# A change to a kernel

A Trainium2 kernel in raw Bass. Each change is traced through the code before it is run; then its result is given, and at the end why.

## The inputs

From the reference program:

~~~python
D_MODEL = 1024
BATCH = 1
SEQ = 512
DEPTH = 2
DEC_BATCH = 8
DEC_SEQ = 1
PAST_LEN = 2048
PAGE_SIZE = 128
N_MIXERS = 2
N_GMLP = (DEPTH + 1) // 2
N_ATT = DEPTH // 2
CHUNK = 128
GMLP_WIDTH = 2 * D_MODEL
GMLP_GROUPS = 8
GMLP_GROUP_DIM = GMLP_WIDTH // GMLP_GROUPS
N_HEADS = 16
HEAD_DIM = D_MODEL // N_HEADS
N_KV_HEADS = 4
GROUP = N_HEADS // N_KV_HEADS
IDX_HEADS = 8
IDX_DIM = 64
TOPK_MAX = 256
Q_BLOCK = 128
ROPE_THETA = 10000.0
IDX_SCALE = (IDX_DIM ** -0.5) * (IDX_HEADS ** -0.5)
ATT_SIZES = (N_HEADS * HEAD_DIM, N_KV_HEADS * HEAD_DIM, N_KV_HEADS * HEAD_DIM,
             IDX_HEADS * IDX_DIM, IDX_DIM, IDX_HEADS)
ATT_PROJ = sum(ATT_SIZES)
PEER_HEADS = 8
N_KEYS = 128
N_EXPERTS = N_KEYS * N_KEYS
PEER_TOPK = 16
PEER_KEY_DIM = 256
PEER_HALF = PEER_KEY_DIM // 2
PEER_BLOCK = 128
EPS = 1e-6
kernel_name = "gmlp_dsa_peer_hybrid_step"
~~~

The reference program's inputs, by name, type and shape:

~~~text
x_prompt: float32 [1, 512, 1024]
x_sample: float32 [8, 1, 1024]
cache_k: float32 [1, 160, 128, 4, 64]
cache_v: float32 [1, 160, 128, 4, 64]
cache_idx_k: float32 [1, 160, 128, 64]
page_table: int32 [8, 16]
norm_mix_g: float32 [2, 1024]
norm_ffn_g: float32 [2, 1024]
gmlp_w_in: float32 [1, 1024, 4096]
gmlp_v_g: float32 [1, 2048]
gmlp_w_s: float32 [1, 8, 128, 128]
gmlp_b_s: float32 [1, 8, 128]
gmlp_w_out: float32 [1, 2048, 1024]
att_w_in: float32 [1, 1024, 2120]
att_q_norm_g: float32 [1, 64]
att_k_norm_g: float32 [1, 64]
att_idx_k_norm_g: float32 [1, 64]
att_w_out: float32 [1, 1024, 1024]
peer_w_q: float32 [2, 1024, 2048]
peer_sub_k1: float32 [2, 128, 128]
peer_sub_k2: float32 [2, 128, 128]
peer_u: float32 [2, 16384, 1024]
peer_v: float32 [2, 16384, 1024]
~~~

## The kernel

This version passes the check below. Parts that the changes do not touch are left out, as marked.

~~~python
import math
from contextlib import ExitStack
import numpy as np
import concourse.bass as bass
from concourse import mybir
F32 = mybir.dt.float32
F32R = mybir.dt.float32r
BF16 = mybir.dt.bfloat16
U32 = mybir.dt.uint32
I32 = mybir.dt.int32
ALU = mybir.AluOpType
ACT = mybir.ActivationFunctionType
AX = mybir.AxisListType.X
P = 128
D = 1024
KC = D // P
TP, TS = 512, 8
T = TP + TS
HT = T // 2
NB = 5
BLOCK = [(b * P, P) for b in range(4)] + [(TP, TS)]
EPS = 1e-6
WIDTH = 2 * D
VT = WIDTH // P
GROUPS = 8
NHEAD, NKV, HD, IH = 16, 4, 64, 8
PH, NK, TOPK = 8, 128, 16
HTN = 2 * PH
SLOTS = PH * TOPK
TG = 16
NG = (T + TG - 1) // TG
CHUNKS = [(NG + 1) // 2, NG // 2]
TW = NG * TG
GRP = 8
LOW = -3.0e38
PHASES = [("v_in", VT), ("u_in", VT), ("w_out", VT), ("q0", HTN), ("s0", NK), ("y0", NK),
          ("att", 20), ("ao", 8), ("q1", HTN), ("s1", NK), ("y1", NK)]
BASE = {}
N_SLABS = 0
for _name, _n in PHASES:
    BASE[_name] = N_SLABS
    N_SLABS += _n
LEN = dict(PHASES)
DVE_TILES = {}
# ... lines 45 to 48 left out
ACT_TILES = {"s0": 0, "s1": NK}
class Count:
    def __init__(self):
        self.at = 0
    def up(self, by=1):
        self.at = self.at + by
        return by
OUTS = {"yT": (P, KC, T), "chunk_v": (TS, WIDTH), "kT": (HD, NKV, T), "vT": (P, 2, T), "kiT": (HD, T)}
TILES = [("ki", 0), ("wi", 0)] + [("qi", j) for j in range(4)] + [("k", j) for j in range(NKV)] + [
    ("v", j) for j in range(2)] + [("q", j) for j in range(8)]
NORMED = {"ki": 2, "k": 1, "q": 0}
ROPED = {"ki", "k", "q", "qi"}
PAST, PAGES, NPOOL = 2048, 16, 160
SK = PAST + 1
UNIT = 4
NU = PAGES // UNIT
UK = UNIT * P
IDX_SCALE = (HD ** -0.5) * (IH ** -0.5)
KEEP_P, KEEP_S = 128, 256
OUT = -1.0e30
def build(nc, a, outs, layers=2):
    LAST_L = layers - 1
    stop_slab = N_SLABS if layers == 2 else BASE["att"]
    es = ExitStack()
    with es:
        def sem(name):
            return es.enter_context(nc.semaphore(name))
        START = 16512
        def at(name, shape, dt, offset):
            assert offset + int(np.prod(shape[1:])) * mybir.dt.size(dt) <= 212800, (name, offset)
            return nc.alloc_sbuf_tensor_at(name, shape, dt, offset=START + offset)
        place = [0]
        def sb(name, shape, dt=F32):
            t = at(name, shape, dt, place[0])
            place[0] += (int(np.prod(shape[1:])) * mybir.dt.size(dt) + 31) // 32 * 32
            return t
# ... lines 85 to 101 left out
        def region(start=None):
            p = [top if start is None else start]
            def take(name, shape, dt=F32):
                t = at(name, shape, dt, p[0])
                p[0] += (int(np.prod(shape[1:])) * mybir.dt.size(dt) + 31) // 32 * 32
                take.end = p[0]
                return t
            take.end = p[0]
            return take
# ... lines 111 to 133 left out
        gelu = take("gelu", [P, 2, T])
# ... lines 135 to 154 left out
        HG = TG // 2
# ... lines 156 to 158 left out
        gout = [take(f"gout{r}", [P, P, TG]) for r in range(2)]
# ... lines 160 to 223 left out
        acc = es.enter_context(nc.psum_tensor("acc", [P, 2, 2, 512], F32))
        misc = es.enter_context(nc.psum_tensor("misc", [P, 4, 512], F32))
        act_d = [nc.dram_tensor(f"act_d{l}", [NK, P, T], F32).ap() for l in range(2)]
        gate_d = [nc.dram_tensor(f"gate_d{l}", [NG, P, NK, TG], F32).ap() for l in range(2)]
        raw_loaded = [sem(f"raw_loaded{r}") for r in range(4)]
        hi_done, lo_done, slab_done = sem("hi_done"), sem("lo_done"), sem("slab_done")
        acc_free_dve, acc_free_act = sem("acc_free_dve"), sem("acc_free_act")
        loaded = sem("loaded")
        sq_done, sumsq_done, ms_done = sem("sq_done"), sem("sumsq_done"), sem("ms_done")
# ... lines 233 to 236 left out
        vrstd_done, vnorm_done = sem("vrstd_done"), sem("vnorm_done")
# ... lines 238 to 246 left out
        hot2_done, hot_done, hot_low_done, gate_mm = sem("hot2_done"), sem("hot_done"), sem("hot_low_done"), sem("gate_mm")
        gate_taken = sem("gate_taken")
        gate_stored = [sem(f"gate_stored{r}") for r in range(2)]
        gelu_done = sem("gelu_done")
        act_stored = [sem(f"act_stored{r}") for r in range(2)]
        group_loaded = [sem(f"group_loaded{r}") for r in range(2)]
        y_mult, y_hi_done, y_lo_done = sem("y_mult"), sem("y_hi_done"), sem("y_lo_done")
# ... lines 254 to 263 left out
        s_idx_done, s_relu_done = sem("s_idx_done"), sem("s_relu_done")
        s_score_done, s_score_taken = sem("s_score_done"), sem("s_score_taken")
        s_log_done, s_log_taken = sem("s_log_done"), sem("s_log_taken")
        log_done, log_taken, nmx_done = sem("log_done"), sem("log_taken"), sem("nmx_done")
        exp_done, ptr_done, pT_done, pv_done = sem("exp_done"), sem("ptr_done"), sem("pT_done"), sem("pv_done")
        o_done, oT_done, oT_hi, oT_lo = sem("o_done"), sem("oT_done"), sem("oT_hi"), sem("oT_lo")
        mask_ready, bias_done, bias_taken = sem("mask_ready"), sem("bias_done"), sem("bias_taken")
        s_top = sem("s_top")
        s_max_done, s_exp_done, s_prob_done = sem("s_max_done"), sem("s_exp_done"), sem("s_prob_done")
        s_ptr_done, s_pT_done = sem("s_ptr_done"), sem("s_pT_done")
        s_pv_done, oS_done = sem("s_pv_done"), sem("oS_done")
        kv_out = sem("kv_out")
        vout = sem("vout")
        block = es.enter_context(nc.Block())
        N_CONST = 11
        N_ATT = 11
        @block.sync
        def _(sp):
            def load(n, r):
                sp.dma_start(raw[r][:], a["slabs"][n].rearrange("p (c m) -> p c m", c=KC)).then_inc(
                    raw_loaded[r], 16)
            sp.dma_start(x[:], a["xT"]).then_inc(loaded, 16)
            for r in range(4):
                load(r, r)
            def loads(first, last):
                with sp.Fori(first // 4, last // 4, 1) as q:
                    for r in range(4):
                        sp.wait_ge(hi_done, q * 4 + (r - 3))
                        sp.wait_ge(lo_done, q * 4 + (r - 3))
                        load(q * 4 + r, r)
            def page(b, u, j):
                return sp.value_load(table[0:1, bass.ds(b * PAGES + u * UNIT + j, 1)], min_val=0, max_val=NPOOL - 1)
            loads(4, min(stop_slab, BASE["ao"] + 4))
            if layers == 2:
                sp.wait_ge(att_loaded, 16 * N_ATT)
                with sp.Fori(0, NU, 1) as u:
                    for b in range(TS):
                        r = b % 4
                        sp.wait_ge(unit_used, u * TS + (b + 1))
                        for j in range(UNIT):
                            sp.dma_start(unit[r][0:HD, 0, j * P:(j + 1) * P],
                                         a["cikT"][bass.ds(page(b, u, j), 1)].squeeze(0)).then_inc(unit_loaded[r], 16)
                with sp.Fori(0, NU, 1) as u:
                    for b in range(TS):
                        r = b % 4
                        sp.wait_ge(unit_used, u * TS + (NU * TS + b + 1))
                        for j in range(UNIT):
                            sp.dma_start(unit[r][:, :, j * P:(j + 1) * P],
                                         a["ckT"][bass.ds(page(b, u, j), 1)].squeeze(0)).then_inc(unit_loaded[r], 16)
                with sp.Fori(0, TS, 1) as b:
                    for u in range(NU):
                        sp.wait_ge(unit_used, b * NU + (2 * NU * TS + u + 1))
                        for j in range(UNIT):
                            sp.dma_start(unit[u][:].rearrange("p a (b f) -> p (a b) f", f=2 * P)[:, j, :],
                                         a["cv"][bass.ds(page(b, u, j), 1)].squeeze(0)).then_inc(unit_loaded[u], 16)
                loads(BASE["ao"] + 4, N_SLABS)
        @block.tensor
        def _(pe):
            def slab(n, r, par, m_hi, m_lo, start=True, stop=True, free=None):
                pe.wait_ge(hi_done, n + 1)
                pe.wait_ge(lo_done, n + 1)
                if free is not None:
                    pe.wait_ge(*free)
                for c in range(KC):
                    for w, m in ((w_hi[r], m_hi), (w_hi[r], m_lo), (w_lo[r], m_hi)):
                        for half in range(2):
                            last = pe.matmul(acc[:, par, half, 0:HT], w[:, c, :],
                                             m(c)[:, half * HT:(half + 1) * HT],
                                             start=start and c == 0 and w is w_hi[r] and m is m_hi,
                                             stop=stop and c == KC - 1 and w is w_lo[r])
                last.then_inc(slab_done, 1)
            def norm(k):
                for c in range(KC):
                    pe.wait_ge(sq_done, k * KC + c + 1)
                    for half in range(2):
                        last = pe.matmul(misc[:, half, 0:HT], ones[:], sq[:, c, half * HT:(half + 1) * HT],
                                         start=c == 0, stop=c == KC - 1)
                last.then_inc(sumsq_done, 1)
                pe.wait_ge(h_lo_done, (k + 1) * KC)
            hh = lambda c: h_hi[:, c, :]
# ... lines 344 to 346 left out
            def turn_v_tile(n, par):
                for b, (t0, w) in enumerate(BLOCK):
                    last = pe.transpose(misc[0:w, 2 * par + b // 4, (b % 4) * P:(b % 4 + 1) * P],
                                        vT[:, par, t0:t0 + w], ident[:])
                last.then_inc(vtr_done, 1)
            def v_steps(n, first):
                for r in range(4):
                    slab(n + r, r % 2, r % 2, hh, hl, free=(acc_free_dve, n + r + 1))
                    if not (first and r == 0):
                        m = n + r - 1
                        pe.wait_ge(acc_free_dve, m + 3)
                        if not first or r >= 3:
                            pe.wait_ge(vtok_done, m - 1)
                        turn_v_tile(m, (r + 1) % 2)
            v_steps(0, True)
            with pe.Fori(4, VT, 4) as n:
                v_steps(n, False)
            pe.wait_ge(acc_free_dve, VT + 2)
            pe.wait_ge(vtok_done, VT - 2)
            turn_v_tile(VT - 1, 1)
            def mix(f):
                par = f % 2
                g = f // (VT // GROUPS)
                if f == 0:
                    pe.wait_ge(vnorm_done, NB)
                if f >= 2:
                    pe.wait_ge(mix_added, 2 * (f - 1))
                for b, (t0, w) in enumerate(BLOCK):
                    rhs = wsT[:, g, :] if b < 4 else wdiag[:, g, :]
                    last = pe.matmul(misc[:, 2 * par + b // 4, (b % 4) * P:(b % 4) * P + w],
                                     vtok[0:w, b, f * P:(f + 1) * P], rhs, start=True, stop=True)
                last.then_inc(mix_done, 1)
            for f in range(VT):
                n = BASE["u_in"] + f
                slab(n, n % 2, n % 2, hh, hl, free=(acc_free_dve, DVE_TILES["u_in"] + f + 1))
                if f >= 4:
# ... lines 383 to 385 left out
            pe.wait_ge(g_lo_done, VT)
            with pe.Fori(0, 8, 2) as m:
                for par in range(2):
                    for kh in range(2):
                        slab(m * 2 + (BASE["w_out"] + 2 * par + kh), kh, par,
                             lambda c: g_hi[:, kh * KC + c, :], lambda c: g_lo[:, kh * KC + c, :],
                             start=kh == 0, stop=kh == 1,
                             free=(acc_free_dve, m + (DVE_TILES["w_out"] + par + 1)) if kh == 0 else None)
            def linear(phase):
                with pe.Fori(0, LEN[phase], 4) as i:
                    for r in range(4):
                        slab(i + (BASE[phase] + r), r % 2, r % 2, hh, hl,
                             free=(acc_free_dve, i + (DVE_TILES[phase] + r + 1)))
            def peer(l):
                base = BASE[f"s{l}"]
                done = [0]
                def s_slab(i, k):
                    slab(i + (base + k), k % 2, k % 2, hh, hl, free=(acc_free_act, i + (ACT_TILES[f"s{l}"] + k + 1)))
                def s_only(count):
                    with pe.Fori(done[0], done[0] + count, 2) as i:
                        s_slab(i, 0)
                        s_slab(i, 1)
                    done[0] += count
                def gates(half, par):
                    pe.wait_ge(hot_done, half + 1)
                    pe.wait_ge(hot_low_done, half + 1)
                    for q in range(2):
                        pe.wait_ge(gate_taken, half * 2 + q + 1)
                        for j in range(4):
                            t = q * 4 + j
                            for k in range(3):
                                last = pe.matmul(misc[:, q, j * P:(j + 1) * P], hot1[par][:, t, :],
                                                 hot_gate[k][par][:, t, :], start=k == 0, stop=k == 2)
                        last.then_inc(gate_mm, 1)
                H0 = l * (2 * NG - 1)
                pe.wait_ge(acc_free_dve, DVE_TILES[f"q{l}"] + HTN + 2)
                pe.wait_ge(subk_loaded, 16 * (l + 1))
                for b, (t0, w) in enumerate(BLOCK):
                    B = l * NB + b
                    if b:
                        pe.wait_ge(gate_taken, 2 * (H0 + b * P // HG) + 2)
                        pe.wait_ge(slotT_done, B)
                    for j in range(4):
# ... lines 429 to 451 left out
                def y_group(j, par):
                    for c in range(GRP):
                        m_hi = lambda k: y_hi[par][:, k, :]
                        m_lo = lambda k: y_lo[par][:, k, :]
                        if c == 0:
                            pe.wait_ge(y_lo_done, j * GRP + (W0 + GRP))
                        slab(j * GRP + (base + c), c % 2, c % 2, m_hi, m_lo,
                             free=(acc_free_dve, j * GRP + (DVE_TILES[f"y{l}"] + c + 1)))
# ... lines 460 to 462 left out
            def attention():
# ... lines 464 to 494 left out
                for b in range(4):
                    pe.transpose(misc[:, 2, b * IH:(b + 1) * IH], wiT[0:IH, b * P:(b + 1) * P], ident[0:IH, 0:IH])
                pe.matmul(misc[0:HD, 3, 0:TS], sel8[:], wiT[0:IH, TP:T], start=True, stop=True).then_inc(prep_done, 1)
                for j in range(2):
                    for b, (t0, w) in enumerate(BLOCK):
# ... lines 500 to 550 left out
                def log_of(i):
                    b, h = divmod(i, NHEAD)
                    p0 = (h % 2) * HD
                    if i >= 2:
                        pe.wait_ge(log_taken, i - 1)
                    pe.matmul(acc[:, 0, i % 2, 0:(b + 1) * P], qA[p0:p0 + HD, h // 2, b * P:(b + 1) * P],
                              kT2[p0:p0 + HD, h // 4, 0:(b + 1) * P], start=True, stop=True).then_inc(log_done, 1)
                def turn(i):
                    b, h = divmod(i, NHEAD)
                    pe.wait_ge(exp_done, i + 1)
                    if i >= 2:
                        pe.wait_ge(pT_done, i - 1)
                    if h < 2 and b:
                        pe.wait_ge(oT_lo, 2 * b)
                    for k in range(b + 1):
                        last = pe.transpose(acc[:, 1, i % 2, k * P:(k + 1) * P], prob[i % 2][:, k * P:(k + 1) * P],
                                            ident[:])
                    last.then_inc(ptr_done, 1)
                def pv(i):
                    b, h = divmod(i, NHEAD)
                    pe.wait_ge(pT_done, i + 1)
                    if i >= 2:
                        pe.wait_ge(o_done, i - 1)
                    for k in range(b + 1):
                        last = pe.matmul(misc[:, i % 2, 0:HD], probT[i % 2][:, k, :],
                                         v_tok[:, k, (h // 4) * HD:(h // 4 + 1) * HD], start=k == 0, stop=k == b)
                    last.then_inc(pv_done, 1)
# ... lines 578 to 639 left out
        def _(act):
            step = Count()
            for par in range(2):
                act.sem_inc(act_stored[par], 16)
                act.sem_inc(gate_stored[par], 16)
            def split(q, r, first=False):
                act.wait_ge(raw_loaded[r], q * 16 + 16)
                if not first:
                    act.wait_ge(slab_done, q * 4 + (r - 1))
                act.activation(w_hi[r % 2][:], raw[r][:], ACT.Copy).then_inc(hi_done, 1)
            def ahead(q, r, last=False):
                if not last:
                    split(q + 1 if r == 3 else q, (r + 1) % 4)
            def norm(k, x_ready):
                for c in range(KC):
                    if x_ready is not None:
                        act.wait_ge(*x_ready(c))
                    act.activation(sq[:, c, :], x[:, c, :], ACT.Square).then_inc(sq_done, 1)
                act.wait_ge(ms_done, k + 1)
                act.activation(rms[:], ms[:], ACT.Sqrt).then_inc(rms_done, 1)
                for c in range(KC):
                    act.wait_ge(hf_done, k * KC + c + 1)
                    act.activation(h_hi[:, c, :], sq[:, c, :], ACT.Copy).then_inc(h_hi_done, 1)
# ... lines 663 to 677 left out
            def v_steps(q, first):
                for r in range(4):
                    ahead(q, r)
                    if not (first and r == 0):
                        m = q * 4 + (r - 1)
                        par = (r + 1) % 2
                        act.wait_ge(vtr_done, m + 1)
                        act.activation(vtok_tile(m, 0, 4), misc[:, 2 * par, :].rearrange("p (b f) -> p b f", b=4),
                                       ACT.Copy)
                        act.activation(vtok_tile(m, 4, 5), misc[0:TS, 2 * par + 1, 0:P].unsqueeze(1),
                                       ACT.Copy).then_inc(vtok_done, 1)
            def vtok_tile(m, b0, b1):
                f = m * P if isinstance(m, int) else m * P
                t = vtok[:, b0:b1, bass.ds(f, P)]
                return t if b0 == 0 else vtok[0:TS, b0:b1, bass.ds(f, P)]
            v_steps(0, True)
            with act.Fori(1, VT // 4, 1) as q:
                v_steps(q, False)
            act.wait_ge(vtr_done, VT)
# ... lines 697 to 707 left out
            for f in range(VT):
                n = BASE["u_in"] + f
                ahead(n // 4, n % 4)
            for f in range(VT):
                if f == 0:
                    act.wait_ge(vnorm_done, NB)
                    act.dma_start(outs["chunk_v"], vtok[0:TS, 4, :]).then_inc(vout, 16)
                    act.wait_ge(slab_done, BASE["w_out"])
                act.wait_ge(g_done, f + 1)
                act.activation(g_hi[:, f, :], u[:, f, :], ACT.Copy).then_inc(g_hi_done, 1)
            def plain(phase, last=False):
                q0 = BASE[phase] // 4
                with act.Fori(q0, q0 + LEN[phase] // 4, 1) as q:
                    for r in range(4):
                        ahead(q, r)
            plain("w_out")
            norm(1, lambda c: (acc_free_dve, DVE_TILES["w_out"] + c + 3))
            plain("q0")
            def peer(l):
                q0 = BASE[f"s{l}"] // 4
                B0 = BASE[f"s{l}"]
                done = [0]
                H0 = l * (2 * NG - 1)
                def s_step(q, r):
                    ahead(q + q0, r)
                    n = q * 4 + r
                    par = r % 2
                    act.wait_ge(slab_done, n + (B0 + 1))
                    act.wait_ge(act_stored[par], (q * 2 + (l * NK // 2 + r // 2 + 1)) * 16)
                    act.activation(gelu[:, par, :].rearrange("p (h t) -> p h t", h=2), acc[:, par, :, 0:HT],
                                   ACT.Gelu_apprx_tanh).then_inc(acc_free_act, 1)
                    act.wait_ge(acc_free_act, n + (l * NK + 3))
                    act.dma_start(act_d[l][n], gelu[:, par, :]).then_inc(act_stored[par], 16)
                def s_only(count):
                    with act.Fori(done[0] // 4, (done[0] + count) // 4, 1) as q:
                        for r in range(4):
                            s_step(q, r)
                    done[0] += count
                def take_gates(half, cpar, hpar, w=HG):
                    for q in range(2):
                        act.wait_ge(gate_mm, half * 2 + q + 1)
                        t0 = hpar * HG + q * 4
                        act.activation(gout[cpar][:, :, t0:t0 + 4].rearrange("p i t -> p t i"),
                                       misc[:, q, :].rearrange("p (t i) -> p t i", t=4),
                                       ACT.Copy).then_inc(gate_taken, 1)
                def store_gates(chunk, cpar, taken):
                    act.wait_ge(gate_taken, taken)
                    act.dma_start(gate_d[l][chunk], gout[cpar][:]).then_inc(gate_stored[cpar], 16)
                for b, (t0, w) in enumerate(BLOCK):
                    B = l * NB + b
                    for j in range(4):
                        act.wait_ge(score_done, 4 * B + j + 1)
                        act.activation(sc[0:w, 4 * j:4 * j + 4, :].rearrange("p k i -> p (k i)"),
                                       misc[0:w, j, :], ACT.Copy).then_inc(score_taken, 1)
                    s_only(8)
                    act.wait_ge(gate_exp_in, B + 1)
                    act.activation(route[0:w, 2], topd[0:w], ACT.Exp).then_inc(gate_exp_done, 1)
                    s_only(4)
                    act.wait_ge(routeT_done, B + 1)
                    act.activation(idxT[:, :, t0:t0 + w], misc[:, 2, 0:2 * P].rearrange("p (k t) -> p k t", k=2)[:, :, 0:w],
                                   ACT.Copy).then_inc(act_step, step.up())
                    act.activation(gateT[:, t0:t0 + w], misc[:, 2, 2 * P:2 * P + w], ACT.Copy).then_inc(
                        act_step, step.up())
                    act.wait_ge(act_step, step.at)
                    act.activation(gate_part[0][:, t0:t0 + w], gateT[:, t0:t0 + w], ACT.Copy).then_inc(slotT_done, 1)
                    if b < 4:
                        C0 = b * P // TG
                        q1 = done[0] // 4
                        with act.Fori(q1, q1 + P // HG // 4, 1) as q:
                            for r in range(4):
                                s_step(q, r)
                                chunk = q * 2 + (C0 - 2 * q1 + r // 2)
                                cpar = r // 2
                                if r % 2 == 0:
                                    act.wait_ge(gate_stored[cpar], (q + (C0 // 2 - q1 + 1 + l * CHUNKS[cpar])) * 16)
                                half = q * 4 + (C0 * 2 - 4 * q1 + r + H0)
                                take_gates(half, cpar, r % 2)
                                if r % 2:
                                    store_gates(chunk, cpar, half * 2 + 4)
                        done[0] += P // HG
                    else:
                        act.wait_ge(gate_stored[0], (NG // 2 + 1 + l * CHUNKS[0]) * 16)
                        take_gates(H0 + TP // HG, 0, 0)
                        store_gates(NG - 1, 0, 2 * (H0 + TP // HG) + 4)
                s_only(NK - done[0])
                J = NK // GRP
                W0 = l * NK
                def load_group(j, par):
                    act.dma_start(abuf[par][:, :, 0:T], act_d[l][bass.ds(j * GRP, GRP)].rearrange("i p t -> p i t")).then_inc(
                        group_loaded[par], 16)
                    act.dma_start(gbuf[par][:], gate_d[l][:, :, bass.ds(j * GRP, GRP), :].rearrange(
                        "n p i t -> p n i t")).then_inc(group_loaded[par], 16)
                def hi_part(j, c, par):
                    act.wait_ge(y_mult, j * GRP + (W0 + c + 1))
                    act.activation(y_hi[par][:, c, :], abuf[par][:, c, 0:T], ACT.Copy).then_inc(y_hi_done, 1)
                for par in range(2):
                    act.wait_ge(act_stored[par], ((l + 1) * (NK // 2) + 1) * 16)
                act.wait_ge(gate_stored[0], ((l + 1) * CHUNKS[0] + 1) * 16)
                act.wait_ge(gate_stored[1], ((l + 1) * CHUNKS[1] + 1) * 16)
                act.wait_ge(pad_done, l + 1)
                load_group(0, 0)
                load_group(1, 1)
                for c in range(GRP):
                    hi_part(0, c, 0)
                yq0 = BASE[f"y{l}"] // 4
                def y_group(jh, par, last):
                    j = jh * 2 + par
                    if last < 2:
                        act.wait_ge(y_lo_done, j * GRP + (W0 + GRP))
                        load_group(j + 2, par)
                    for c in range(GRP):
                        ahead(j * 2 + (yq0 + c // 4), c % 4, last=(l == LAST_L and last == 3 and c == GRP - 1))
                        if last < 3:
                            if c == 0:
                                act.wait_ge(slab_done, j * GRP + BASE[f"y{l}"])
                            hi_part(j + 1, c, 1 - par)
                with act.Fori(0, J // 2 - 1, 1) as jh:
                    y_group(jh, 0, 0)
                    y_group(jh, 1, 0)
                y_group(J // 2 - 1, 0, 2)
                y_group(J // 2 - 1, 1, 3)
            def attention():
                base = BASE["att"]
                q0 = base // 4
                n_norm = [0]
                def after(s):
                    if TILES[s][0] in NORMED:
                        act.wait_ge(hs_taken, n_norm[0] + 1)
                        act.activation(rms_h[:], ms_h[:], ACT.Sqrt).then_inc(rms_h_done, 1)
                        n_norm[0] += 1
                for s in range(20):
                    ahead(q0 + s // 4, s % 4)
                    if TILES[s][0] in NORMED:
                        act.wait_ge(traw_done, sum(k in ROPED for k, _ in TILES[:s]) + 1)
# ... lines 842 to 861 left out
                for u in range(NU + 1):
                    n = UK if u < NU else 1
                    act.wait_ge(unit_used, 4 + TS * (u + 1)) if u < NU else act.wait_ge(s_idx_done, 1)
                    act.activation(relu_s[:, u * UK:u * UK + n], misc[0:HD, 2 + (u % 2), 0:n], ACT.Relu).then_inc(
                        s_relu_done, 1)
                act.wait_ge(s_score_done, NU + 1)
                for u in range(NU + 1):
                    n = UK if u < NU else 1
                    act.wait_ge(unit_used, 4 + TS * (NU + u + 1)) if u < NU else act.wait_ge(s_log_done, 1)
                    act.activation(logits[:, u * UK:u * UK + n], misc[:, 2 + (u % 2), 0:n], ACT.Copy).then_inc(
                        s_log_taken, 1)
                def exp_of(i):
                    b = i // NHEAD
                    n = (b + 1) * P
                    act.wait_ge(nmx_done, i + 1)
                    act.activation(prob[i % 2][:, 0:n], prob[i % 2][:, 0:n], ACT.Exp, bias=nmx[:, i:i + 1],
                                   scale=HD ** -0.5, accum_out=psums[:, i:i + 1]).then_inc(exp_done, 1)
                def take_turned(i):
                    b = i // NHEAD
                    act.wait_ge(ptr_done, i + 1)
                    if i >= 2:
                        act.wait_ge(pv_done, i - 1)
                    act.activation(probT[i % 2][:, 0:b + 1, :], acc[:, 1, i % 2, 0:(b + 1) * P].rearrange(
                        "p (k t) -> p k t", t=P), ACT.Copy).then_inc(pT_done, 1)
# ... lines 886 to 914 left out
                act.wait_ge(act_step, step.at)
                act.activation(h_hi[:, :, TP:T], oS[:], ACT.Copy).then_inc(oS_done, 1)
                plain("ao")
            peer(0)
# ... lines 919 to 930 left out
        def _(dve):
# ... lines 932 to 950 left out
            def halves(t):
                return t.rearrange("p (h t) -> p h t", h=2)
# ... lines 953 to 958 left out
            def v_steps(n, first):
                for r in range(4):
                    dve.wait_ge(slab_done, n + r + 1)
                    if not first or r >= 2:
                        dve.wait_ge(vtr_done, n + r - 1)
                    dve.tensor_copy(halves(vT[:, r % 2, :]), acc[:, r % 2, :, 0:HT]).then_inc(acc_free_dve, 1)
# ... lines 965 to 978 left out
            def mixed(f):
                par, g = f % 2, f // (VT // GROUPS)
                dve.wait_ge(mix_done, f + 1)
                if f >= 2:
                    dve.wait_ge(g_done, f - 1)
                dve.tensor_tensor(mixb[:, par, 0:TP].rearrange("p (b t) -> p b t", b=4),
                                  misc[:, 2 * par, :].rearrange("p (b t) -> p b t", b=4),
                                  mbias[:, g, :].unsqueeze(1).to_broadcast([P, 4, P]), ALU.add).then_inc(mix_added, 1)
                dve.tensor_scalar(mixb[:, par, TP:T], misc[:, 2 * par + 1, 0:TS], mbias[:, g, 0:1], None,
                                  ALU.add).then_inc(mix_added, 1)
                dve.wait_ge(mix_added, 2 * (f + 1))
                dve.tensor_tensor(u[:, f, :], u[:, f, :], mixb[:, par, :], ALU.mult).then_inc(g_done, 1)
            for f in range(VT):
                n = BASE["u_in"] + f
                dve.wait_ge(slab_done, n + 1)
                dve.tensor_copy(halves(u[:, f, :]), acc[:, n % 2, :, 0:HT]).then_inc(acc_free_dve, 1)
# ... lines 995 to 1004 left out
            for m in range(8):
                dve.wait_ge(slab_done, BASE["w_out"] + 2 * m + 2)
                dve.tensor_tensor(halves(x[:, m, :]), halves(x[:, m, :]), acc[:, m % 2, :, 0:HT], ALU.add).then_inc(
                    acc_free_dve, 1)
            norm(1)
            def q_tiles(l):
                with dve.Fori(0, HTN // 2, 1) as i:
                    for r in range(2):
                        dve.wait_ge(slab_done, i * 2 + (BASE[f"q{l}"] + r + 1))
                        dve.tensor_copy(halves(qT[:, bass.ds(i * 2 + r, 1), :].squeeze(1)),
                                        acc[:, r, :, 0:HT]).then_inc(acc_free_dve, 1)
# ... lines 1016 to 1029 left out
            def routing(l, b):
                t0, w = BLOCK[b]
                B = l * NB + b
# ... lines 1033 to 1068 left out
                dve.reciprocal(gsum[0:w, 1], gsum[0:w, 0]).then_inc(dve_step, step.up())
                dve.wait_ge(dve_step, step.at)
                dve.tensor_tensor(route[0:w, 2], route[0:w, 2],
                                  gsum[0:w, 1].unsqueeze(2).to_broadcast([w, PH, TOPK]), ALU.mult).then_inc(
                    route_done, 1)
            def one_hots(half, t0, par, first):
                if not first:
                    dve.wait_ge(gate_mm, half * 2 - 2)
                    dve.wait_ge(hot_low_done, half - 1)
                shape = [P, HG, P]
                key = iota[:].unsqueeze(1).to_broadcast(shape)
                dve.tensor_tensor(hot1[par][:], idxT[:, 0, bass.ds(t0, HG)].unsqueeze(2).to_broadcast(shape), key,
                                  ALU.is_equal)
                dve.tensor_tensor(hot2[par][:], idxT[:, 1, bass.ds(t0, HG)].unsqueeze(2).to_broadcast(shape), key,
                                  ALU.is_equal).then_inc(hot2_done, 1)
                dve.wait_ge(hot2_done, half + 1)
                for k in range(2):
                    last = dve.tensor_tensor(hot_gate[k][par][:], hot2[par][:],
                                             gate_part[k][:, bass.ds(t0, HG)].unsqueeze(2).to_broadcast(shape),
                                             ALU.mult)
                last.then_inc(hot_done, 1)
            def peer(l):
                if l:
                    dve.wait_ge(kv_out, 48)
                q_tiles(l)
                H0 = l * (2 * NG - 1)
                for b, (t0, w) in enumerate(BLOCK):
                    B = l * NB + b
                    routing(l, b)
                    dve.wait_ge(slotT_done, B + 1)
                    for k in range(2):
                        dve.tensor_tensor(gateT[:, t0:t0 + w], gateT[:, t0:t0 + w], gate_part[k][:, t0:t0 + w],
                                          ALU.subtract).then_inc(dve_step, step.up())
                        dve.wait_ge(dve_step, step.at)
                        dve.tensor_copy(gate_part[k + 1][:, t0:t0 + w], gateT[:, t0:t0 + w]).then_inc(dve_step,
                                                                                                     step.up())
                        dve.wait_ge(dve_step, step.at)
                    dve.sem_inc(gate_parts_done, 1)
                    if b < 4:
                        hb = H0 + t0 // HG
                        lead = 1 if hb == 0 else 0
                        if lead:
                            for par in range(2):
                                one_hots(hb + par, t0 + par * HG, par, True)
                        with dve.Fori(lead, P // TG, 1) as i:
                            for par in range(2):
                                one_hots(i * 2 + (hb + par), i * TG + (t0 + par * HG), par, False)
                    else:
                        one_hots(H0 + TP // HG, TP, 0, False)
                for par in range(2):
                    dve.wait_ge(act_stored[par], ((l + 1) * (NK // 2) + 1) * 16)
                dve.wait_ge(gate_stored[0], ((l + 1) * CHUNKS[0] + 1) * 16)
                dve.wait_ge(gate_stored[1], ((l + 1) * CHUNKS[1] + 1) * 16)
                dve.memset(abuf[0][:, :, T:TW], 0.0).then_inc(dve_step, step.up())
                dve.memset(abuf[1][:, :, T:TW], 0.0).then_inc(dve_step, step.up())
                dve.wait_ge(dve_step, step.at)
                dve.sem_inc(pad_done, 1)
                W0 = l * NK
                J = NK // GRP
                GL0 = l * (J // 2)
                def weigh(j, jh, c, par):
                    if c == 0:
                        dve.wait_ge(group_loaded[par], jh * 32 + 32 * (GL0 + 1))
                    dve.tensor_tensor(abuf[par][:, c, :].rearrange("p (n t) -> p n t", t=TG),
                                      abuf[par][:, c, :].rearrange("p (n t) -> p n t", t=TG),
                                      gbuf[par][:, :, c, :], ALU.mult).then_inc(y_mult, 1)
                for c in range(GRP):
                    weigh(0, 0, c, 0)
                def y_group(jh, par, last):
                    for c in range(GRP):
                        j = jh * 2 + par
                        if not last:
                            weigh(j + 1, jh + par, c, 1 - par)
                        dve.wait_ge(slab_done, j * GRP + (BASE[f"y{l}"] + c + 1))
                        dve.wait_ge(acc_free_dve, j * GRP + (DVE_TILES[f"y{l}"] + c + 2 - GRP + 1))
                        dve.tensor_tensor(halves(x[:, c, :]), halves(x[:, c, :]), acc[:, c % 2, :, 0:HT],
                                          ALU.add).then_inc(acc_free_dve, 1)
                with dve.Fori(0, J // 2 - 1, 1) as jh:
                    y_group(jh, 0, False)
                    y_group(jh, 1, False)
                y_group(J // 2 - 1, 0, False)
                y_group(J // 2 - 1, 1, True)
            def attention():
                base = BASE["att"]
                n_norm, n_rot = [0], [0]
                dve.wait_ge(att_loaded, 16 * N_ATT)
# ... lines 1155 to 1161 left out
                def after(s):
# ... lines 1163 to 1180 left out
                    if kind in NORMED:
# ... lines 1182 to 1185 left out
                        dve.tensor_tensor(dest[kind](j), ra[:], rms_h[:], ALU.mult).then_inc(rope_done, 1)
                    else:
                        dve.tensor_tensor(dest[kind](j), ra[:], rb[:], ALU.add).then_inc(rope_done, 1)
                for s in range(20):
# ... lines 1190 to 1211 left out
                def diag(t, width):
                    return t.rearrange("p (b w) -> p b w", w=width)
# ... lines 1214 to 1217 left out
                for h in range(NHEAD):
                    p, kk, odd = h // 8, h // 4 % 2, h % 2
                    dve.tensor_copy(diag(qM[:, p, :], P + 16)[kk * HD:(kk + 1) * HD, :, h],
                                    qA[odd * HD:(odd + 1) * HD, h // 2, TP:T]).then_inc(dve_step, step.up())
                for p in range(2):
                    for kk in range(2):
                        dve.tensor_copy(knew[kk * HD:(kk + 1) * HD, p, :],
                                        kT2[kk * HD:(kk + 1) * HD, 2 * p + kk, TP:T]).then_inc(dve_step, step.up())
                dve.wait_ge(dve_step, step.at)
                dve.sem_inc(qM_ready, 1)
# ... lines 1228 to 1267 left out
                def biased(i):
                    b = i // NHEAD
                    n = (b + 1) * P
                    dve.wait_ge(log_done, i + 1)
                    if i >= 2:
                        dve.wait_ge(ptr_done, i - 1)
                    dve.tensor_tensor_reduce(out=prob[i % 2][:, 0:n], in0=acc[:, 0, i % 2, 0:n], in1=idxs[:, b, 0:n],
                                             scale=1.0, scalar=LOW, op0=ALU.add, op1=ALU.max,
                                             accum_out=mx[:, i:i + 1]).then_inc(log_taken, 1)
                    dve.wait_ge(log_taken, i + 1)
                    dve.tensor_scalar(nmx[:, i:i + 1], mx[:, i:i + 1], -(HD ** -0.5), None, ALU.mult).then_inc(
                        nmx_done, 1)
                def output(i):
                    h = i % NHEAD
                    dve.wait_ge(exp_done, i + 1)
                    dve.reciprocal(rinv[:, i:i + 1], psums[:, i:i + 1]).then_inc(dve_step, step.up())
                    dve.wait_ge(dve_step, step.at)
                    dve.wait_ge(pv_done, i + 1)
                    dve.tensor_scalar(o_tok[:, h * HD:(h + 1) * HD], misc[:, i % 2, 0:HD],
                                      rinv[:, i:i + 1], None, ALU.mult).then_inc(o_done, 1)
# ... lines 1288 to 1309 left out
                for u in range(NU + 1):
                    n = UK if u < NU else 1
                    dve.wait_ge(bias_done, u + 1)
                    part = logits[:, u * UK:u * UK + n]
# ... lines 1314 to 1326 left out
                dve.wait_ge(oS_done, 1)
                dve.tensor_tensor(h_lo[:, :, TP:T], oS[:], h_hi[:, :, TP:T].bitcast(F32), ALU.subtract).then_inc(
                    oS_done, 1)
                for m in range(8):
                    dve.wait_ge(slab_done, BASE["ao"] + m + 1)
                    dve.tensor_tensor(halves(x[:, m, :]), halves(x[:, m, :]), acc[:, m % 2, :, 0:HT], ALU.add).then_inc(
                        acc_free_dve, 1)
                dve.wait_ge(acc_free_dve, DVE_TILES["ao"] + 8 + 2)
            n_traw = [0]
            peer(0)
# ... lines 1337 to 1343 left out
        def _(pool):
            def split(q, r, first=False):
                pool.wait_ge(hi_done, q * 4 + (r + 1))
                if not first:
                    pool.wait_ge(slab_done, q * 4 + (r - 1))
                pool.tensor_tensor(w_lo[r % 2][:], raw[r][:], w_hi[r % 2][:].bitcast(F32), ALU.subtract).then_inc(
                    lo_done, 1)
            def ahead(q, r, last=False):
                if not last:
                    split(q + 1 if r == 3 else q, (r + 1) % 4)
            def plain(q0, count):
                with pool.Fori(q0, q0 + count, 1) as q:
                    for r in range(4):
                        ahead(q, r)
            split(0, 0, first=True)
            for r in range(4):
                ahead(0, r)
            plain(1, BASE["s0"] // 4 - 1)
            def peer(l):
                q0 = BASE[f"s{l}"] // 4
                done = 0
                H0 = l * (2 * NG - 1)
                def gate_low(half, t0, par, first=False):
                    shape = [P, HG, P]
                    pool.wait_ge(hot2_done, half + 1)
                    if not first:
                        pool.wait_ge(gate_mm, half * 2 - 2)
                    pool.tensor_tensor(hot_gate[2][par][:], hot2[par][:],
                                       gate_part[2][:, bass.ds(t0, HG)].unsqueeze(2).to_broadcast(shape),
                                       ALU.mult).then_inc(hot_low_done, 1)
                for b, (t0, w) in enumerate(BLOCK):
                    B = l * NB + b
                    plain(q0 + done // 4, 3)
                    done += 12
                    pool.wait_ge(gate_parts_done, B + 1)
                    if b < 4:
                        def steps(i, first):
                            for r in range(4):
                                ahead(i + (q0 + done // 4), r)
                                gate_low(i * 4 + (H0 + t0 // HG + r), i * 4 * HG + (t0 + r * HG), r % 2,
                                         first and r < 2)
                        if B == 0:
                            steps(0, True)
                        with pool.Fori(1 if B == 0 else 0, P // HG // 4, 1) as i:
                            steps(i, False)
                        done += P // HG
                    else:
                        gate_low(H0 + TP // HG, TP, 0)
                plain(q0 + done // 4, (NK - done) // 4)
                W0 = l * NK
                J = NK // GRP
                def low_part(j, c, par):
                    pool.wait_ge(y_hi_done, j * GRP + (W0 + c + 1))
                    pool.tensor_tensor(y_lo[par][:, c, :], abuf[par][:, c, 0:T], y_hi[par][:, c, :].bitcast(F32),
                                       ALU.subtract).then_inc(y_lo_done, 1)
                for c in range(GRP):
                    low_part(0, c, 0)
                yq0 = BASE[f"y{l}"] // 4
                def y_group(j, par, last):
                    for c in range(GRP):
                        ahead(j * 2 + (yq0 + c // 4), c % 4, last=l == LAST_L and last and c == GRP - 1)
                        if not last:
                            low_part(j + 1, c, 1 - par)
                with pool.Fori(0, J - 2, 2) as j:
                    y_group(j, 0, False)
                    y_group(j + 1, 1, False)
                y_group(J - 2, 0, False)
                y_group(J - 1, 1, True)
            peer(0)
            if layers == 2:
                plain(BASE["att"] // 4, (BASE["s1"] - BASE["att"]) // 4)
                peer(1)
                pool.wait_ge(kv_out, 48)
            pool.wait_ge(acc_free_dve, DVE_TILES[f"y{LAST_L}"] + NK + 2)
            pool.dma_start(outs["yT"], x[:]).then_inc(stored, 16)
            pool.wait_ge(stored, 16)
            pool.wait_ge(vout, 16)
def _slabs(w):
    n = w.shape[1] // P
    return w.reshape(KC, P, n, P).transpose(2, 1, 0, 3).reshape(n, P, D)
def att_slabs(i):
    w = np.asarray(i["att_w_in"])[0]
    q, k, v, qi, ki, wi = np.split(w, np.cumsum([NHEAD * HD, NKV * HD, NKV * HD, IH * HD, HD]), axis=1)
    twice = np.concatenate([k[:, j // 2 * HD:(j // 2 + 1) * HD] for j in range(2 * NKV)], 1)
    pad = np.concatenate([wi, np.zeros((D, P - IH), np.float32)], 1)
    return [_slabs(np.concatenate([ki, ki, pad, qi, twice, v, q], 1)), _slabs(np.asarray(i["att_w_out"])[0])]
def rotary():
    f = np.float32
    half = HD // 2
    inv = np.exp(f(-math.log(10000.0)) * np.arange(half, dtype=f) / f(half)).astype(f)
    pos = np.concatenate([np.arange(TP), np.full(TS, PAST)]).astype(f)
    ang = (pos[None, :] * inv[:, None]).astype(f)
    swap = np.zeros((P, P), f)
    for m in range(P):
        swap[m ^ half, m] = -1.0 if m % HD < half else 1.0
    return np.tile(np.cos(ang), (4, 1)).astype(f), np.tile(np.sin(ang), (4, 1)).astype(f), swap
def layout(i, layers=2):
# ... lines 1441 to 1444 left out
    for l in range(layers):
        if l == 1:
            slabs += att_slabs(i)
        slabs.append(_slabs(np.asarray(i["peer_w_q"])[l]))
        slabs.append(np.asarray(i["peer_u"])[l].reshape(P, NK, KC, P).transpose(1, 3, 2, 0).reshape(NK, P, D))
        slabs.append(np.asarray(i["peer_v"])[l].reshape(P, NK // GRP, GRP, KC, P).transpose(1, 3, 0, 2, 4).reshape(
            NK, P, D))
    xs = np.concatenate([np.asarray(i["x_prompt"])[0], np.asarray(i["x_sample"])[:, 0]], 0)
    ws = np.asarray(i["gmlp_w_s"])[0]
# ... lines 1454 to 1471 left out
    if layers == 2:
        cos, sin, swap = rotary()
        g = np.stack([np.tile(np.asarray(i[n])[0], 2) for n in ("att_q_norm_g", "att_k_norm_g", "att_idx_k_norm_g")], 1)
        ck = np.asarray(i["cache_k"])[0]
        own = np.arange(P)[:, None] // 16 == np.arange(TS)[None, :]
        arrays |= {
# ... lines 1478 to 1481 left out
            "sel8": np.tile(np.eye(IH, dtype=f), (1, TS)),
# ... lines 1483 to 1490 left out
def kernel(**inputs):
# ... lines 1492 to 1495 left out
    a = {n: nc.dram_tensor(f"{n}_in", v.shape, mybir.dt.from_np(v.dtype), kind="ExternalInput").ap()
         for n, v in arrays.items()}
    outs = {n: nc.dram_tensor(f"{n}_out", s, F32, kind="ExternalOutput").ap() for n, s in OUTS.items()}
# ... lines 1499 to 1507 left out
~~~

## The check

Each version is built for the chip and then run in the instruction-level simulator with its race detector on. The run must end, and the outputs must be finite and agree with the reference within bounds. A version can fail by a data race, a semaphore race, a deadlock, NaN or inf, wrong values, a read of memory that it has not written, or a refusal by the build. The simulator fills memory that was never written with NaN and refuses most reads of bytes that still belong to an earlier tile.

## Change 1, to the kernel above

~~~diff
--- before.py
+++ after.py
@@ -285,15 +285,49 @@
             sp.dma_start(x[:], a["xT"]).then_inc(loaded, 16)
             for r in range(4):
                 load(r, r)
+            def next_load(q, r):
+                sp.wait_ge(hi_done, q * 4 + (r - 3))
+                sp.wait_ge(lo_done, q * 4 + (r - 3))
+                load(q * 4 + r, r)
             def loads(first, last):
                 with sp.Fori(first // 4, last // 4, 1) as q:
                     for r in range(4):
-                        sp.wait_ge(hi_done, q * 4 + (r - 3))
-                        sp.wait_ge(lo_done, q * 4 + (r - 3))
-                        load(q * 4 + r, r)
+                        next_load(q, r)
+            def peer_loads(l, last):
+                q0 = BASE[f"s{l}"] // 4
+                H0 = l * (2 * NG - 1)
+                done = [0]
+                def step(q, r):
+                    next_load(q + (q0 + 1), r)
+                    n = q * 4 + r
+                    sp.wait_ge(acc_free_act, n + (l * NK + 3))
+                    sp.dma_start(act_d[l][n], gelu[:, r % 2, :]).then_inc(act_stored[r % 2], 16)
+                def steps(count):
+                    with sp.Fori(done[0] // 4, (done[0] + count) // 4, 1) as q:
+                        for r in range(4):
+                            step(q, r)
+                    done[0] += count
+                def store_gates(chunk, cpar, taken):
+                    sp.wait_ge(gate_taken, taken)
+                    sp.dma_start(gate_d[l][chunk], gout[cpar][:]).then_inc(gate_stored[cpar], 16)
+                for b in range(4):
+                    steps(12)
+                    q1 = done[0] // 4
+                    with sp.Fori(q1, q1 + P // HG // 4, 1) as q:
+                        for r in range(4):
+                            step(q, r)
+                            if r % 2:
+                                half = q * 4 + (b * P // HG - 4 * q1 + r + H0)
+                                store_gates(q * 2 + (b * P // TG - 2 * q1 + r // 2), r // 2, half * 2 + 4)
+                    done[0] += P // HG
+                steps(12)
+                store_gates(NG - 1, 0, 2 * (H0 + TP // HG) + 4)
+                steps(NK - done[0])
+                loads(BASE[f"s{l}"] + NK + 4, last)
             def page(b, u, j):
                 return sp.value_load(table[0:1, bass.ds(b * PAGES + u * UNIT + j, 1)], min_val=0, max_val=NPOOL - 1)
-            loads(4, min(stop_slab, BASE["ao"] + 4))
+            loads(4, BASE["s0"] + 4)
+            peer_loads(0, min(stop_slab, BASE["ao"] + 4))
             if layers == 2:
                 sp.wait_ge(att_loaded, 16 * N_ATT)
                 with sp.Fori(0, NU, 1) as u:
@@ -316,7 +350,8 @@
                         for j in range(UNIT):
                             sp.dma_start(unit[u][:].rearrange("p a (b f) -> p (a b) f", f=2 * P)[:, j, :],
                                          a["cv"][bass.ds(page(b, u, j), 1)].squeeze(0)).then_inc(unit_loaded[u], 16)
-                loads(BASE["ao"] + 4, N_SLABS)
+                loads(BASE["ao"] + 4, BASE["s1"] + 4)
+                peer_loads(1, N_SLABS)
         @block.tensor
         def _(pe):
             def slab(n, r, par, m_hi, m_lo, start=True, stop=True, free=None):
@@ -736,8 +771,6 @@
                     act.wait_ge(act_stored[par], (q * 2 + (l * NK // 2 + r // 2 + 1)) * 16)
                     act.activation(gelu[:, par, :].rearrange("p (h t) -> p h t", h=2), acc[:, par, :, 0:HT],
                                    ACT.Gelu_apprx_tanh).then_inc(acc_free_act, 1)
-                    act.wait_ge(acc_free_act, n + (l * NK + 3))
-                    act.dma_start(act_d[l][n], gelu[:, par, :]).then_inc(act_stored[par], 16)
                 def s_only(count):
                     with act.Fori(done[0] // 4, (done[0] + count) // 4, 1) as q:
                         for r in range(4):
@@ -750,9 +783,6 @@
                         act.activation(gout[cpar][:, :, t0:t0 + 4].rearrange("p i t -> p t i"),
                                        misc[:, q, :].rearrange("p (t i) -> p t i", t=4),
                                        ACT.Copy).then_inc(gate_taken, 1)
-                def store_gates(chunk, cpar, taken):
-                    act.wait_ge(gate_taken, taken)
-                    act.dma_start(gate_d[l][chunk], gout[cpar][:]).then_inc(gate_stored[cpar], 16)
                 for b, (t0, w) in enumerate(BLOCK):
                     B = l * NB + b
                     for j in range(4):
@@ -776,19 +806,15 @@
                         with act.Fori(q1, q1 + P // HG // 4, 1) as q:
                             for r in range(4):
                                 s_step(q, r)
-                                chunk = q * 2 + (C0 - 2 * q1 + r // 2)
                                 cpar = r // 2
                                 if r % 2 == 0:
                                     act.wait_ge(gate_stored[cpar], (q + (C0 // 2 - q1 + 1 + l * CHUNKS[cpar])) * 16)
                                 half = q * 4 + (C0 * 2 - 4 * q1 + r + H0)
                                 take_gates(half, cpar, r % 2)
-                                if r % 2:
-                                    store_gates(chunk, cpar, half * 2 + 4)
                         done[0] += P // HG
                     else:
                         act.wait_ge(gate_stored[0], (NG // 2 + 1 + l * CHUNKS[0]) * 16)
                         take_gates(H0 + TP // HG, 0, 0)
-                        store_gates(NG - 1, 0, 2 * (H0 + TP // HG) + 4)
                 s_only(NK - done[0])
                 J = NK // GRP
                 W0 = l * NK
@@ -1090,6 +1116,8 @@
             def peer(l):
                 if l:
                     dve.wait_ge(kv_out, 48)
+                else:
+                    dve.wait_ge(vout, 16)
                 q_tiles(l)
                 H0 = l * (2 * NG - 1)
                 for b, (t0, w) in enumerate(BLOCK):
@@ -1379,9 +1407,9 @@
                     if b < 4:
                         def steps(i, first):
                             for r in range(4):
-                                ahead(i + (q0 + done // 4), r)
                                 gate_low(i * 4 + (H0 + t0 // HG + r), i * 4 * HG + (t0 + r * HG), r % 2,
                                          first and r < 2)
+                                ahead(i + (q0 + done // 4), r)
                         if B == 0:
                             steps(0, True)
                         with pool.Fori(1 if B == 0 else 0, P // HG // 4, 1) as i:
~~~

### Trace

1. Hunks, in order.
   - Sync: `next_load` factors out the old slab load. `peer_loads` mixes slab loads with the stores of `gelu` to `act_d` and `gout` to `gate_d`. It touches `hi_done`, `lo_done`, `raw_loaded`, `acc_free_act`, `act_stored`, `gate_taken` and `gate_stored`.
   - Sync: the calls become `loads(4, BASE["s0"]+4)` with `peer_loads(0, ...)`, and later `loads(BASE["ao"]+4, BASE["s1"]+4)` with `peer_loads(1, N_SLABS)`.
   - Scalar: `s_step` loses its `acc_free_act` wait and its store.
   - Scalar: `store_gates` and its two calls go, and so does `chunk`.
   - Vector: `peer(0)` waits `vout` 16.
   - GpSimd: inside `steps`, `gate_low` now precedes `ahead`.

2. Slab coverage. The bases are s0 = 16+16+16+16 = 64, y0 = 192, att = 320, ao = 340, q1 = 348, s1 = 364, y1 = 492, and N_SLABS = 620. `loads(4, 68)` covers slabs 4 to 67. `step(q, r)` loads slab (q+q0+1)*4+r, so n=0 gives 68 and n=127 gives 195. `loads(196, 344)` follows. In the second half come `loads(344, 368)`, then steps for 368 to 495, then `loads(496, 620)`. Each slab is loaded once, in order, and every bound divides by 4.

3. Step counts. Each of four blocks has 12+16 = 28 steps, making 112. Twelve more give 124, and `steps(NK - done[0])` adds 4, so there are 128 stores. Scalar runs 8+4 and 16 per block, 8+4 in the last block, then 4. The counts agree and each parity gets 64 stores. That matches the final wait `((l + 1) * (NK // 2) + 1) * 16`, given the initial 16 from `act.sem_inc`.

4. Store threshold. PE waits `acc_free_act` at n+1 before slab n, and needs tile n-2 freed. The count therefore begins at 2, and gelu n brings it to n+3. The Sync wait `n + (l*NK + 3)` is the old Scalar wait, so gelu n is complete before the read. For n=0 it is 3; for n=127 in layer 1 it is 258. The line that sets the initial value is left out, but the old wait had the same number.

5. Can Scalar overwrite `gelu[par]` under the store? `s_step` waits `act_stored[par]` at (2q + l*64 + r//2 + 1)*16. For n=2 that is 32: the initial 16 and the full store 0. For n=127 in layer 0 it is 64*16: the initial one and 63 stores. Only one store per parity is then in flight, so a count cannot be filled by a later DMA's partial increments. The full multiple of 16 is what the Trainium skill's DMA page requires for landed data. This closes both a data race and a semaphore race there.

6. Gate stores. Block 0 has q1 = 3. At q=3, r=1: half = 12+(0-12+1) = 1, chunk = 6+(0-6+0) = 0, and the wait is 2*1+4 = 6. PE's gates(0) waits 1 and 2 on `gate_taken`, so the initial count is 2, and halves 0 and 1 bring it to 6. At q=6, r=3: half 15, chunk 7, wait 34. The last is half 64, chunk 32: wait 132 = 2+2*65. In layer 1, H0 = 65. All are the old expressions. Before `gout[0]` is rewritten for chunk 2, Scalar waits `gate_stored[0]` at 32, the initial 16 plus chunk 0. The last chunk waits 17*16, the initial plus 16 even chunks. These increments now come from the Sync queue, still one in flight per semaphore.

7. Does the slab pipeline deadlock, since Sync now blocks on gelu? Scalar at step n splits slab base+n+1. Sync issued that slab at step n-3, before waiting on gelu n-3. Gelu n-3 needs slab n-3 and the split of n-2, both loaded earlier. Sync's load at step n waits for hi and lo of slab base+n, which Scalar and GpSimd give at step n-1. Each dependency points backwards.

8. Do gate waits stop Sync in a cycle? After an interleaved step n with odd r it holds until that step's half is taken. By then slabs up to n+4 are issued. Scalar needs only n+1 to reach `take_gates` for that half. PE lines for the interleave are left out, but a gate group placed even two slabs later would find its slabs loaded. In the last block, 12 steps give loads up to slab base+127, while Scalar and GpSimd have split only up to base+124 before half 64. No cycle appears.

9. GpSimd reorder. At step n, `gate_low(half)` needs `hot2_done` half+1 and `gate_mm` 2*half-2, which is gates(half-2). PE can have used slabs through n, whose lo part came from the previous `ahead`. Gates(half-2) need `hot_low_done` half-1, given by the earlier `gate_low`, and takes of half-3. Vector's `one_hots(half)` needs the same `gate_mm` and `hot_low_done` half-1. None needs slab n+1. First trip: `hot2_done` 1 comes from Vector with no slab behind it that GpSimd has yet to split. Operands and buffers are unchanged, and `w_lo` keeps its `slab_done` wait.

10. What relied on the removed Scalar waits? The DMA was what needed gelu complete; the engine's next write to that buffer waits `act_stored`, which implies completion of the gelu and the store. `gout` halves are written at different t0, and reuse waits `gate_stored`. `idxT` and `gateT` have their own `act_step` wait. Before `load_group` and the `abuf` memset, both parities of both semaphores are waited in full, on Scalar and on Vector. The DRAM read of `act_d` and `gate_d` is ordered by the same waits, now across queues.

11. `chunk_v` DMA. It reads `vtok`, and only GpSimd's tail waited on it. Could `gelu`, `gout` or other buffers share its bytes? Some of the layout is left out. The new `dve.wait_ge(vout, 16)` precedes `q_tiles`; Vector's evacuation feeds PE through `acc_free_dve`, and PE's `slab_done` and `score_done` precede Scalar's `sc` and `gelu` writes. All peer writes on Scalar, and GpSimd's gate products, therefore follow the landed DMA. The DMA is issued before `w_out`, waiting only `vnorm_done`, so this adds no cycle. The later `vout` wait at 16 on GpSimd stays true.

12. Legality. Sync's DMAs read SBUF and write DRAM in the same dtype, with no cast or transpose, which the Trainium skill's DMA page allows on Sync. `gelu`, `gout`, `act_d`, `gate_d` and the semaphores are created before the block. The shapes are [P, T] and [P, P, TG] against matching targets. No memory is added.

13. Weighing. No fault was found. The riskiest new access is Sync's read of `gelu[:, r % 2, :]` against Scalar's next write, closed by the `acc_free_act` wait at n+3 and the `act_stored[par]` wait. The main remainder is hidden aliasing with `vtok`, which the new `vout` wait covers from `q_tiles` on. The forecast is a pass.

Verdict before the run: it passes the check (chance of passing: 86 in 100).

### Result

The version passed the check.

## Why change 1 passed

A near version failed with a data race:

~~~text
RaceCondition: Single-core race (core 0)
WRITE(hot_gate1_0_114) without proper synchronization with prior op READ(vtok_73) that updates vout to 16, but this WRITE only waited on vout >= 0. The prior op is SDMA packets on HWDGE queue of Activation (qActDynamicHW) engines 0,1,2,3,4,5,6,7 (#12 on engine 0).
Prior Instruction I-15573 : ACT DMACopy wait:S[vnorm_done]>=5 out=[dt.float32@chunk_v_out_set:[[2048, 8], [1, 2048]]] in=[dt.float32@vtok_73_set+8192:[[10240, 8], [1, 2048]]] queue=qActDynamicHW mode=Copy oob_is_err=True cce_op=AluOpType.bypass single_packet=False ant_dge_precooked=True  update:S[vout]+=16
[cut]
~~~

From that version to this one:

~~~diff
--- before.py
+++ after.py
@@ -1117,4 +1117,6 @@
                 if l:
                     dve.wait_ge(kv_out, 48)
+                else:
+                    dve.wait_ge(vout, 16)
                 q_tiles(l)
                 H0 = l * (2 * NG - 1)
~~~

The weak place is the `chunk_v` DMA, which reads `vtok` while later peer buffers share its bytes. The near version's message names the pair: `READ(vtok_73)`, updating `vout`, against `WRITE(hot_gate1_0_114)`, which "only waited on vout >= 0". The write is Vector's `hot_gate[k][par]` product in `one_hots` of layer 0, likely the one with k = 1 and par = 0, to judge by the buffer's name.

The kernel before change 1 had no Vector wait on `vout` either. The likely protection was indirect. Scalar issued its `act_d` stores on the same Activation queue after `chunk_v`. Its waits on `act_stored` preceded `slotT_done`, on which Vector waits before `one_hots`. By n=11 that wait is 96, the initial 16 plus five stores. The Trainium skill's DMA page says each ring is consumed in order and the increment lands only after earlier writes from that engine. Those stores span 128 partitions, so 16 engines, and include engines 0 to 7 of the message.

Change 1 moves the stores to Sync's separate ring, so `act_stored` no longer proves anything about `chunk_v`. The near version differs only by lacking `dve.wait_ge(vout, 16)`. With it before `q_tiles(l)`, Vector's write follows the landed DMA, and Scalar and GpSimd inherit the order through the q slabs. The deciding rule, full completion before reuse, is in the message and the DMA page.

On a chip. No chip run of this version is shown, and a pass in the simulator leaves that open.

The trace in hindsight. The forecast was right. Step 11 decided it: it placed the `vout` wait before `q_tiles` and followed it to the peer writes of the other engines. Step 10 is incomplete: listing what the removed Scalar work protected, it missed the order that `act_stored` on the Activation queue gave to `chunk_v`. Step 13 therefore ranked the `gelu` read as riskiest, while the near run failed on `vtok`. The message settles step 11's doubt whether peer buffers share `vtok`'s bytes: `hot_gate1_0_114` does. Steps 8 and 9 rested partly on left-out PE lines; the pass shows no deadlock there in the simulator.

To carry over. When DMAs move from one issuing engine to another, list every earlier DMA left on the old queue whose completion was implied only by waits on the moved ones, and find a direct wait on its own semaphore before its buffer's bytes are reused.
